# A change to a kernel

A Trainium2 kernel in raw Bass. Each change is traced through the code before it is run; then its result is given, and at the end why.

## The inputs

From the reference program:

~~~python
D_MODEL = 1024
BATCH = 1
SEQ = 256
DEPTH = 2
N_CONV_LAYERS = DEPTH // 2
N_MLA_LAYERS = DEPTH - N_CONV_LAYERS
CONV_WIDTH = 3
V_HEAD_DIM = 128
N_HEADS = D_MODEL // V_HEAD_DIM
QK_NOPE_DIM = 128
QK_ROPE_DIM = 64
KV_LORA_RANK = D_MODEL // 4
Q_LORA_RANK = 3 * D_MODEL // 8
D_FF = -(-8 * D_MODEL // (3 * 256)) * 256
ROPE_THETA = 10000.0
RMS_EPS = 1e-6
Q_BLOCK = 128
DEPTH_2 = 1
EPS = 1e-6
GRID_W = 64
D_MIX = D_MODEL
GLA_HEADS = 4
GLA_DK = 64
GLA_DV = 128
GLA_KEY_WIDTH = GLA_HEADS * GLA_DK
GLA_WIDTH = GLA_HEADS * GLA_DV
GLA_GATE_RANK = 16
GLA_GATE_NORM = 16.0
GLA_CHUNK = 64
ATT_HEADS = 8
ATT_KV_HEADS = 2
ATT_HEAD_DIM = 64
ATT_WIDTH = ATT_HEADS * ATT_HEAD_DIM
ATT_KV_WIDTH = ATT_KV_HEADS * ATT_HEAD_DIM
N_GROUPS = 8
EXPERTS_PER_GROUP = 8
N_EXPERTS = N_GROUPS * EXPERTS_PER_GROUP
TOP_K = 2
D_EXPERT = 512
MOE_BLOCK = 128
D_IN = 2336
_drawn_inputs = setup_inputs
def setup_inputs(seed=0):
    out = dict(first_inputs(seed))
    for name, value in second_inputs(seed + 1).items():
        if name != "x":
            out[name + "_2"] = value
    return out
def setup_inputs(seed=0):
    import zlib
    import numpy as np
    out = dict(_drawn_inputs(seed))
    spreads = {}
    factors = {'conv_ffn_norm_g': 3.571,
     'kv_norm_g': 6.471,
     'kv_latent_norm_g': 5.748,
     'mla_norm_g': 8.0,
     'mla_q_norm_g': 8.0,
     'mla_ffn_norm_g': 3.34,
     'gla_up_fwd_bias_2': 3.766,
     'gla_up_bwd_bias_2': 4.036,
     'gla_out_gain_2': 4.461,
     'q_norm_gain_2': 3.543,
     'k_norm_gain_2': 4.444,
     'att_out_gain_2': 4.831,
     'norm2_gain_2': 2.947,
     'b_group_2': 8.0,
     'b_expert_2': 7.219,
     'final_gain_2': 2.826}
    for name, (base, spread) in spreads.items():
        noise = np.random.default_rng([zlib.crc32(name.encode()), seed]).standard_normal(out[name].shape)
        drawn = base * np.exp(spread * noise) if base else spread * noise
        out[name] = __import__('jax').numpy.asarray(drawn.astype(out[name].dtype))
    for name, factor in factors.items():
        out[name] = (out[name] * factor).astype(out[name].dtype)
    return out
~~~

## The kernel

This version passes the check below. Parts that the changes do not touch are left out, as marked.

~~~python
import concourse.bass as bass
from concourse import mybir
import numpy as np
F32 = mybir.dt.float32
F32R = mybir.dt.float32r
I32 = mybir.dt.int32
U32 = mybir.dt.uint32
ALU = mybir.AluOpType
ACT = mybir.ActivationFunctionType
AX = mybir.AxisListType.X
P = 128
T = 256
TT = T // P
D = 1024
# ... lines 15 to 29 left out
NE = NG * EPG
DE = 512
CAP = 32
QUAD = P // CAP
BIG_NEG = -3.0e38
UNIT = 2048
# ... lines 36 to 73 left out
        at, n = CONST[name]
# ... lines 75 to 86 left out
    for tt in range(TT):
        t = tt * P + p
        row, col = (t // 64).astype(np.float32), (t % 64).astype(np.float32)
        ang = np.concatenate([row[:, None] * inv, col[:, None] * inv], axis=1).astype(np.float32)
        at = CONST["ax_cos"][0] + 32 * tt
        c[:, at:at + 32] = np.cos(ang)
        at = CONST["ax_sin"][0] + 32 * tt
# ... lines 94 to 98 left out
def program(nc, a, consts_d, out):
    sems, chained = {}, {}
    def s(name):
        name = chained.get(name, name)
        if name not in sems:
            sems[name] = nc.alloc_semaphore(name)
        return sems[name]
    stages = {}
    for kind, runs in (
            ("acc", [("cv", 3), ("ffn1", 3), ("mla", 3), ("ffn2", 2), ("mix", 2)]),
            ("sq", [("cv", 1), ("ffn1", 1), ("mla", 1), ("ffn2", 1)]),
            ("tree", [("cv", 1), ("ffn1", 1), ("mla", 1), ("ffn2", 1)]),
            ("sum", [("cv", 1), ("ffn1", 1), ("mla", 1), ("ffn2", 1)]),
            ("ssq", [("latq", 1), ("latkv", 1), ("end1", 2), ("n1", 2), ("g", 2), ("a", 1),
# ... lines 113 to 127 left out
    for sem, runs in (
            ("win_pe", [("logits", 1), ("aqT", 1), ("akT", 1), ("gscores", 1), ("kl_T", 1), ("kv", 1), ("own", 1), ("past", 1)]),
            ("win_dve", [("zt", 1), ("absx", 1), ("gqk_read", 1), ("d1d3", 1), ("qe_ke", 1), ("kl", 1), ("masked", 1), ("states", 1), ("osum", 2)]),
            ("win_act", [("qk_read", 1), ("gate_read", 1), ("softplus", 1), ("sg_read", 1), ("e", 4), ("gv_read", 1), ("klt", 1), ("past_read", 1)])):
# ... lines 132 to 135 left out
    def mark(name, n):
        sem, base = stages.get(name, (name, 0))
        return s(sem), base + n
# ... lines 139 to 147 left out
    late_consts, frow = (nc.alloc_sbuf_tensor_at(name, [P, D], F32, offset=behind + 4 * D * q) for q, name in enumerate(("late_consts", "frow")))
# ... lines 149 to 170 left out
    at = nc.lookup_mloc(x_slots).addr
    xS_hi, xS_lo, xT_hi, xT_lo = (nc.alloc_sbuf_tensor_at(name, [P, KD, T], F32R, offset=at + 4 * UNIT * q)
                                  for q, name in enumerate(("xS_hi", "xS_lo", "xT_hi", "xT_lo")))
    WORK = 14336
    work = sb("work", [P, WORK])
    h = sb("h", [P, TT, D])
    small = sb("small", [P, 248])
# ... lines 178 to 183 left out
    ps = nc.alloc_psum_tensor("ps", [P, 8, 512], F32)
# ... lines 185 to 188 left out
        at, n = CONST[name]
# ... lines 190 to 193 left out
    def wk(at, n):
        assert at + n <= WORK
        return work[:, at:at + n]
    def bank(b, n=512, at=0):
        return ps[:, b, at:at + n]
    def num(u, i=None):
        return u if i is None else i * RAW + u
    def load(sp, u, unit, i=None):
# ... lines 202 to 211 left out
    def pair_hi(act, q):
        u = U_WOUT + q
        act.wait_ge(s(f"raw_full{u % RAW}"), 16 * (u // RAW + 1))
        act.activation(pair_part(q, 0)[0], pair_part(q, 1)[1], ACT.Copy).then_inc(s("hi_done"), 1)
# ... lines 216 to 219 left out
    def split_hi(act, u, n, i=None):
# ... lines 221 to 224 left out
        act.activation(w_split[:, u % SPLIT, 0, 0:n], raw[:, u % RAW, 0:n], ACT.Copy).then_inc(s("hi_done"), 1)
# ... lines 226 to 231 left out
        at = slice(n * half, n * half + n)
# ... lines 233 to 235 left out
    def first_hi(act, half):
        at = slice(HALF_UNIT * half, HALF_UNIT * half + HALF_UNIT)
        act.wait_ge(s(("first_half", "raw_full0")[half]), 16)
        act.activation(w_split[:, 0, 0, at], raw[:, 0, at], ACT.Copy).then_inc(s(("first_hi", "hi_done")[half]), 1)
    def first_lo(dve, half):
        at = slice(HALF_UNIT * half, HALF_UNIT * half + HALF_UNIT)
# ... lines 242 to 284 left out
    def by_output(pe, u, x, ks, first=False, last_unit=False, i=None, chunks=range(KD)):
# ... lines 286 to 295 left out
    def by_token(pe, u, outs, x, chunks, k, c, n, first, last_unit, cols=None, i=None, between=None, ready=None, tiles=range(TT)):
        unit_ready(pe, u, i)
        hi, lo = weights(u, k, c)
        for tt in tiles:
# ... lines 300 to 317 left out
        for tt in range(TT):
# ... lines 319 to 361 left out
    SQ = (2048, 8448)
    SQT = 0
    def square(act, tag, q, tt):
# ... lines 365 to 367 left out
        act.activation(wk(SQ[0], D), h[:, tt, :], ACT.Square, accum_out=small[:, tt:tt + 1]).then_inc(s("all_ssq"), 1)
# ... lines 369 to 384 left out
        for tt in range(TT):
# ... lines 386 to 388 left out
    def turn_rows(pe, prev, tag, tt, ks):
        pe.wait_ge(*mark(f"{prev}_h", 1 if tt == 0 else 2 + ks[0] // 4))
# ... lines 391 to 397 left out
        for ks in (range(4), range(4, KD)):
# ... lines 399 to 443 left out
    def both_rstd_dve(dve, tag, b):
        dve.wait_ge(*mark(f"{tag}_sum", 1))
        dve.tensor_scalar(small[:, 2:4], bank(b, 2), 1.0 / D, EPS, ALU.mult, ALU.add).then_inc(s("all_mean"), 1)
        dve.wait_ge(*mark(f"{tag}_rstd", 1))
    def both_rstd_pool(pool, tag, at=4):
        pool.wait_ge(*mark(f"{tag}_mean", 1))
        pool.tensor_tensor(small[:, at:at + 2], small[:, 2:4], const("half")[:, 0:1].broadcast_to([P, 2]), ALU.pow).then_inc(s("all_rstd"), 1)
# ... lines 451 to 453 left out
        for tt in range(TT):
# ... lines 455 to 458 left out
        for tt in range(TT):
# ... lines 460 to 466 left out
    def operand_act(act, tag, psum_tag, banks, gain, dst, first=0, at=0, also=None):
# ... lines 468 to 475 left out
    def operand_dve(dve, tag, banks, gain, dst, first=0):
# ... lines 477 to 488 left out
    CONV_ORDER = (1, 2, 0)
# ... lines 490 to 522 left out
    def conv_act(act):
# ... lines 524 to 534 left out
        for j in range(JC):
# ... lines 536 to 545 left out
            act.activation(wk(CV, 512), bank(conv_bank(j, 0)), ACT.Copy).then_inc(s("cv_c"), 1)
# ... lines 547 to 631 left out
    def rows_of_tokens_act(act):
        for b in range(4):
            act.wait_ge(s("h_turned"), b + 1)
            act.activation(h[:, b // 2, 512 * (b % 2):512 * (b % 2) + 512], bank(4 + b), ACT.Copy).then_inc(s("h_rows"), 1)
    def ffn_pe(pe, n, base):
# ... lines 637 to 642 left out
        def down(u, slot_j, jj, i=None, last_block=False):
            pe.wait_ge(s(f"{t}_alo"), jj)
            x = (aT_hi[:, slot_j], aT_lo[:, slot_j])
            if n == 1:
                last = by_output(pe, u, x, [0, 1], last_unit=last_block, i=i)
            else:
                last = by_token(pe, u, ACC, x, [0, 1], 2, D, 512, False, last_block, i=i,
                                between=first_rows(pe, "ffn2", "n1") if last_block else None)
            last.then_inc(s("used"), 1)
# ... lines 652 to 738 left out
        for first, count, width in groups:
# ... lines 740 to 756 left out
    def rope_tables_dve(dve):
# ... lines 758 to 762 left out
        for tt in range(TT):
# ... lines 764 to 774 left out
        dve.tensor_scalar(ang, ang, -1.0, float(np.pi / 2), ALU.mult, ALU.add).then_inc(s("angles"), 1)
# ... lines 776 to 893 left out
        for tt in range(TT):
# ... lines 895 to 902 left out
        for half in range(2):
# ... lines 904 to 925 left out
        for half in range(2):
            out_half(3, half)
    def mla_act(act):
# ... lines 929 to 933 left out
        def latent_squares(units, b, n, at):
# ... lines 935 to 938 left out
            last.then_inc(s("all_ssq"), 1)
# ... lines 940 to 948 left out
        def queries_read(done, first, heads, b):
            act.wait_ge(*done)
            act.activation(wk(QN + T * first, T * heads), ps[:, b:b + heads // 2, :].rearrange("p b n -> p (b n)"), ACT.Copy).then_inc(s("qn_read"), 1)
        def keys_read(q, b):
            act.wait_ge(s("keys"), q + 1)
            act.activation(wk(KN + 1024 * q, 1024), ps[:, b:b + 2, :].rearrange("p b n -> p (b n)"), ACT.Copy).then_inc(s("kn_read"), 1)
        def rotated_read(half):
            act.wait_ge(s("qpe_T"), half + 1)
            act.activation(wk(QPT + 512 * half, 512), bank(half), ACT.Copy).then_inc(s("qpt"), 1)
        def head(t):
# ... lines 959 to 967 left out
            if 1 <= t <= HEADS:
# ... lines 969 to 972 left out
                act.activation(wk(PT + 384 * (v % 2), 384), bank(2, 384), ACT.Copy).then_inc(s("pt_read"), 1)
            if t >= 2:
                v = t - 2
                act.wait_ge(s("att"), v + 1)
                act.activation(xT_hi[:, v, :], bank(3, T, T * (v % 2)), ACT.Copy).then_inc(s("at_hi"), 1)
# ... lines 978 to 981 left out
        act.activation(wk(KPT, T), bank(3, T), ACT.Copy).then_inc(s("kpt"), 1)
# ... lines 983 to 985 left out
        for half in range(2):
# ... lines 987 to 1004 left out
    def mla_dve(dve):
# ... lines 1006 to 1015 left out
        for tt in range(TT):
# ... lines 1017 to 1024 left out
        for tt in range(TT):
# ... lines 1026 to 1030 left out
        for tt in range(TT):
# ... lines 1032 to 1035 left out
        def rotate(b):
# ... lines 1037 to 1039 left out
            dve.sem_inc(s("qpe"), 1)
# ... lines 1041 to 1096 left out
    def end1_dve(dve):
# ... lines 1098 to 1101 left out
        dve.tensor_scalar(small[:, 2:4], small[:, 0:2], 1.0 / D, EPS, ALU.mult, ALU.add).then_inc(s("all_mean"), 1)
        for tt in range(TT):
            dve.tensor_tensor(h[:, tt, :], h[:, tt, :], wk(GROW, D), ALU.mult).then_inc(s("gained"), 1)
# ... lines 1105 to 1108 left out
        dve.tensor_scalar(small[:, 22:24], small[:, 20:22], 1.0 / D, EPS, ALU.mult, ALU.add).then_inc(s("all_mean"), 1)
        for tt in range(TT):
# ... lines 1111 to 1114 left out
    def end1_act(act):
# ... lines 1116 to 1119 left out
        for tt in range(TT):
            act.wait_ge(s("gained"), tt + 1)
            act.activation(wk(D * tt, D), h[:, tt, :], ACT.Square, accum_out=small[:, 6 + tt:7 + tt]).then_inc(s("all_ssq"), 1)
# ... lines 1123 to 1125 left out
        pool.tensor_tensor(small[:, 24:26], small[:, 22:24], const("half")[:, 0:1].broadcast_to([P, 2]), ALU.pow).then_inc(s("all_rstd"), 1)
# ... lines 1127 to 1175 left out
        for tt in range(TT):
# ... lines 1177 to 1180 left out
    def gla_scores_pe(pe):
        pe.wait_ge(*mark("qe_ke", 1))
        pe.wait_ge(*mark("sg_read", 1))
        for d in range(2):
            for n in range(NCH):
                for r in range(2):
                    for par in range(2):
                        rows = slice(64 * par, 64 * par + 64)
# ... lines 1189 to 1202 left out
    def gla_kv_pe(pe):
        pe.wait_ge(*mark("klt", 1))
        for odd in (1, 0):
            if not odd:
                pe.wait_ge(*mark("masked", 1))
            for d, n in ((d, n) for d in range(2) for n in range(NCH) if n % 2 == odd and n != (NCH - 1, 0)[d]):
                rows = slice(64 * (n % 2), 64 * (n % 2) + 64)
# ... lines 1210 to 1220 left out
        for tt in range(TT):
# ... lines 1222 to 1226 left out
    def gla_past_pe(pe):
        for n in range(NCH):
            half = slice(64 * (n % 2), 64 * (n % 2) + 64)
            for r in range(2):
                for par in range(2):
                    rows = slice(64 * par, 64 * par + 64)
# ... lines 1233 to 1241 left out
        for tt in range(TT):
# ... lines 1243 to 1249 left out
    def win_act(act):
# ... lines 1251 to 1255 left out
        for tt in range(TT):
# ... lines 1257 to 1271 left out
        act_step(act, act.activation(blk(5), blk(3), ACT.Exp, scale=-1.0))
# ... lines 1273 to 1276 left out
        for tt in range(TT):
# ... lines 1278 to 1283 left out
        act.activation(wk(KT, T), bank(2, T), ACT.Copy).then_inc(s("akt"), 1)
        act.wait_ge(*mark("d1d3", 1))
        act.activation(blk(4), blk(2), ACT.Exp).then_inc(s("e"), 1)
        act.activation(blk(6), blk(2), ACT.Exp, scale=-1.0).then_inc(s("e"), 1)
# ... lines 1288 to 1291 left out
        for tt in range(TT):
# ... lines 1293 to 1299 left out
        for at, first, n in parts:
# ... lines 1301 to 1303 left out
        for at, first, n in parts:
# ... lines 1305 to 1311 left out
    def rope_tabs_pool(pool):
        pool.wait_ge(s("rowp"), 16 * 4)
        for kind in range(2):
            even, odd = (rowp[:, 64 * kind:64 * kind + 64].rearrange("p (c e) -> p c e", e=2)[:, :, e] for e in range(2))
# ... lines 1316 to 1330 left out
        for tt in range(TT):
# ... lines 1332 to 1336 left out
        for tt in range(TT):
# ... lines 1338 to 1407 left out
    def gla_masked_dve(dve):
        dve.wait_ge(s("mask_room"), 1)
        dve.wait_ge(*mark("gscores", 1))
        for d in range(2):
            for half in range(2):
                rows = slice(64 * half, 64 * half + 64)
                at = CONST["keep_b" if d else "keep_f"][0]
                mask = cst[rows, at:at + 64].bitcast(U32)[:, None, :].broadcast_to([64, 4, 64])
                for par in range(2):
                    dst = work[rows, A[(3, 7)[d]]:A[(3, 7)[d]] + 1024].rearrange("p (g c) -> p g c", c=2 * P)[:, :, par * P + 64 * half:par * P + 64 * half + 64]
                    src = ps[rows, 6 + par, 256 * d:256 * d + 256].rearrange("p (g c) -> p g c", c=64)
                    last = dve.copy_predicated(dst, mask, src)
        last.then_inc(s("masked"), 1)
    def gla_states_dve(dve):
# ... lines 1422 to 1425 left out
        for q in range(3):
            for d in range(2):
                n = q + 1 if d == 0 else 2 - q
                m = n - 1 if d == 0 else n + 1
                for r in range(2):
# ... lines 1431 to 1433 left out
                    else:
                        prev = wk(A[(5, 8)[d]] + 256 * (m - 1 if d == 0 else m) + DV * r, DV)
                        at = A[2] + 512 * d + T * r + CH * m + LAST[d]
                        last = dve.scalar_tensor_tensor(dst, prev, work[:, at:at + 1], added(d, m, r), ALU.mult, ALU.add)
# ... lines 1438 to 1443 left out
        for tt in range(TT):
# ... lines 1445 to 1455 left out
    def gqa_pe(pe):
        def scores(t):
            c, par = slot(t)
            rows = slice(64 * par, 64 * par + 64)
            for tt in range(TT):
                last = pe.matmul(bank(t % 2, T, T * tt), xw(QT, 1024)[rows, T * c + P * tt:T * c + P * tt + P],
                                 work[rows, KT:KT + T], start=True, stop=True, skip_group_check=True)
# ... lines 1463 to 1470 left out
        def weighted(v):
# ... lines 1472 to 1474 left out
            for tt in range(TT):
                for kk in range(TT):
                    last = pe.matmul(bank(O_BANK, AD, T * tt + AD * (v % 4)), xw(PT2 + 512 * (v % 2) + T * kk + P * tt, P),
                                     wk(AV + P * kk + AD * (v // 4), AD), start=kk == 0, stop=kk == 1, skip_group_check=True)
            last.then_inc(s("aatt"), 1)
        def w_out(q):
            by_token(pe, U_WOUT + q, ACC, oT, [2 * q, 2 * q + 1], 2, D, 512, q == 0, q == 3,
                     between=first_rows(pe, "mix", "n2") if q == 3 else None).then_inc(s("used"), 1)
        def part_out(q, tt, part):
            unit_ready(pe, U_WOUT + q)
            hi, lo = weights(U_WOUT + q, 2, D)
            cs = slice(512 * part, 512 * part + 512)
            for i, ch in enumerate((2 * q, 2 * q + 1)):
                last = passes(pe, ACC[tt][part], oT[0][:, ch, tt * P:(tt + 1) * P], oT[1][:, ch, tt * P:(tt + 1) * P],
# ... lines 1489 to 1535 left out
        for tt in range(TT):
# ... lines 1537 to 1539 left out
    def gqa_act(act):
        for t in range(AH + 1):
            if t < AH:
# ... lines 1543 to 1546 left out
                for tt in range(TT):
                    last = act.activation(xw(PB2 + 512 * (t % 2) + T * tt, T), bank(t % 2, T, T * tt), ACT.Exp,
                                          bias=small[:, m + tt:m + tt + 1], scale=AD ** -0.5,
                                          accum_out=small[:, m + 2 + tt:m + 3 + tt])
                last.then_inc(s("aexps"), 1)
            if t == 4:
                act.wait_ge(*mark("past", 1))
                act.activation(blk(0), ps[:, 6:8, :].rearrange("p b n -> p (b n)"), ACT.Copy).then_inc(s("past_read"), 1)
            if t >= 1:
# ... lines 1556 to 1559 left out
                act.activation(xw(PT2 + 512 * (v % 2), 512), bank(P_BANK), ACT.Copy).then_inc(s("apt_read"), 1)
            if t >= 7:
                pair_hi(act, t - 6)
            if t == 1:
                act.wait_ge(*mark("kl_T", 1))
                act.activation(blk(6), ps[:, 4:6, :].rearrange("p b n -> p (b n)"), ACT.Copy).then_inc(s("klt"), 1)
            if t == 4:
                for tt in range(TT):
                    act.wait_ge(*mark("osum", tt + 1))
                    for q in range(4 * tt, 4 * tt + 4):
                        last = act.activation(wk(A[2] + P * q, P), wk(OSUM + P * q, P), ACT.Square, accum_out=small[:, 64 + q:65 + q])
                    last.then_inc(s("all_ssq"), 1)
# ... lines 1572 to 1574 left out
        for tt in range(TT):
            last = act.activation(wk(A[2] + 512 * tt, 512), xw(OA + 512 * tt, 512), ACT.Square, accum_out=small[:, 164 + tt:165 + tt])
        last.then_inc(s("all_ssq"), 1)
        operand_act(act, "mo", "on_T", [(ON_BANK, 2), (ON_BANK + 1, 2)], lambda k: col("att_out", k), oT, first=4)
    def gqa_dve(dve):
# ... lines 1580 to 1623 left out
        for tt in range(TT):
            last = dve.tensor_scalar(xw(ON + 512 * tt, 512), xw(OA + 512 * tt, 512), small[:, 168 + tt:169 + tt], None, ALU.mult)
        last.then_inc(s("on"), 1)
        operand_dve(dve, "mo", [(ON_BANK, 2), (ON_BANK + 1, 2)], lambda k: col("att_out", k), oT, first=4)
# ... lines 1628 to 1632 left out
    GU, SI, AT, YS, ST = 8448, 8704, 8832, 9088, 9600
    N2 = 0
    BLK = D // QUAD
    xstat = wk(XSTAT, 1024).rearrange("p (k m) -> p k m", m=P)
    astat = [wk(AT + 128 * b, 128).rearrange("p (c j m) -> p c j m", c=2, m=CAP) for b in range(2)]
    RANK_BANK, COUNT_BANK = (0, 2), 2
    N2_SUM, N2_MEAN = 4, 6
    def residual(pe, parts):
        for j in parts:
            for tt in range(TT):
                pe.matmul(bank(4 + j, BLK, BLK * tt), ident, h[:, tt, BLK * j:BLK * j + BLK], start=tt == 0, stop=True, skip_group_check=True)
    def first_gather(pe, tt):
        pe.wait_ge(s(("sel_first", "sel")[tt]), 1)
        for half, b in enumerate((3, 1)):
            for k in range(4 * half, 4 * half + 4):
                last = pe.matmul(bank(b, P, (k % 4) * P), h[:, tt, P * k:P * k + P], sel[:, tt, :],
                                 start=tt == k % 4 == 0, stop=tt == 1, skip_group_check=True)
            if tt:
                last.then_inc(s(("x_first", "x_second")[half]), 1)
    def router_pe(pe):
        def logits(tt):
            for k in range(KD):
# ... lines 1655 to 1658 left out
                last = pe.matmul(bank(4 + tt, NG + NE), wk(XT2 + T * k + P * tt, P), wr[:, k, :], start=k == 0, stop=k == KD - 1,
                                 skip_group_check=True)
# ... lines 1661 to 1670 left out
        pe.matmul(bank(RANK_BANK[0], NE), const("before"), a0, start=True, stop=True, skip_group_check=True).then_inc(s("ranks"), 1)
        pe.matmul(bank(RANK_BANK[1], NE), const("ones"), a0, start=True, stop=False, skip_group_check=True)
# ... lines 1673 to 1676 left out
        pe.matmul(bank(RANK_BANK[1], NE), const("before"), a1, start=False, stop=True, skip_group_check=True).then_inc(s("ranks"), 1)
        residual(pe, (0,))
    def x_half(act, quad):
        act.wait_ge(s("x_first"), quad + 1)
        for k in range(4):
            last = act.activation(xstat[:, k, :], bank(3, P, P * k), ACT.Copy, scale=col("norm2", k))
        last.then_inc(s("xa"), 1)
    def router_act(act):
        def squares(tt):
# ... lines 1686 to 1688 left out
            act.activation(wk(SQ[1], D), h[:, tt, :], ACT.Square, accum_out=tiny[:, N2_SUM + tt:N2_SUM + tt + 1]).then_inc(s("all_ssq"), 1)
        def turned(tt, b):
            act.wait_ge(*mark("n2_T", 4 * tt + b + 1))
            for q in range(2):
                last = act.activation(wk(XT2 + 512 * b + T * q + P * tt, P), bank(b, P, T * q + P * tt), ACT.Copy, scale=col("norm2", 2 * b + q))
# ... lines 1694 to 1702 left out
        for tt in range(TT):
            m = 40 * tt
            act.wait_ge(s("gmax"), tt + 1)
            act.activation(wk(TMP + 16 * tt, NG), wk(LG + 72 * tt, NG), ACT.Exp, bias=small[:, m + 8:m + 9],
                           accum_out=small[:, m + 9:m + 10]).then_inc(s("gsum"), 1)
        for tt in range(TT):
# ... lines 1709 to 1711 left out
    def router_dve(dve):
        def add_part(q):
            tt, at, n = ((0, 0, D), (1, 0, 512), (1, 512, 512))[q]
# ... lines 1715 to 1718 left out
            src = ps[:, 4 + 2 * tt + at // 512:4 + 2 * tt + (at + n) // 512, :].rearrange("p b n -> p (b n)")
# ... lines 1720 to 1725 left out
        def mean(tt):
            dve.wait_ge(*mark("n2_ssq", tt + 1))
            dve.tensor_scalar(tiny[:, N2_MEAN + tt:N2_MEAN + tt + 1], tiny[:, N2_SUM + tt:N2_SUM + tt + 1], 1.0 / D, EPS, ALU.mult, ALU.add)\
                .then_inc(s("all_mean"), 1)
# ... lines 1730 to 1733 left out
        mean(0)
        add_part(2)
        turned(1, 1)
        mean(1)
# ... lines 1738 to 1768 left out
        def first_select(tt):
# ... lines 1770 to 1772 left out
            dve.tensor_tensor(sel[:, tt, :].rearrange("p (j m) -> p j m", j=QUAD), iota[:, None, 1:CAP + 1].broadcast_to([P, QUAD, CAP]),
                              wk(RANK + NE * tt, QUAD)[:, :, None].broadcast_to([P, QUAD, CAP]), ALU.is_equal)\
# ... lines 1775 to 1783 left out
    def by_tile(at, n=1):
        return small[:, 0:80].rearrange("p (t c) -> p t c", c=40)[:, :, at:at + n]
    def choices_dve(dve):
# ... lines 1787 to 1793 left out
        for tt in range(TT):
            last = dve.tensor_scalar(wk(GATE + NE * tt, NE), wk(ONE + 128 * tt, NE), by_tile(36)[:, tt, :], None, ALU.mult)
        dve_step(dve, last)
        for tt in range(TT):
# ... lines 1798 to 1802 left out
        more = T // CAP - 1
        for q in range(more):
            last = dve.tensor_scalar(small[:, 131 + q:132 + q], small[:, 130:131], float(CAP * (q + 1)), None, ALU.is_gt)
# ... lines 1806 to 1810 left out
    def round_count(eng):
        return eng.value_load(rounds_i[0:1, 0:1], min_val=1, max_val=T // CAP)
# ... lines 1813 to 1818 left out
    QUADS = NE // QUAD
    FIRST_STEP, LOOP = 6, 4
    LOOPS = (NE - 2 - FIRST_STEP) // LOOP
    DOUBLES = 3 * NE
# ... lines 1823 to 1825 left out
    RING_FROM, IN_RING = 3 * FIRST_STEP - 1, 6
    assert LOOPS * LOOP + FIRST_STEP == NE - 2 and LOOP == QUAD
# ... lines 1828 to 1836 left out
    def expert_loop(eng, r, step):
        with eng.Fori(0, LOOPS) as i:
            for q in range(FIRST_STEP, FIRST_STEP + LOOP):
                step(i * LOOP + q, r * NE + i * LOOP + q, r * QUADS + i * (LOOP // QUAD) + q // QUAD, q, True, (r, i))
    def one_step(step, r, e, more):
        i = LOOPS if e >= FIRST_STEP else 0
        step(e, r * NE + e, r * QUADS + e // QUAD, e - i * LOOP, more, (r, i))
    def slot_of(d):
# ... lines 1845 to 1850 left out
        if k in (2, 9):
            return wk(0 if k == 2 else OUT_AT, 2 * UNIT).rearrange("p (u n) -> p u n", u=2)
        if k in (3, 4):
            at = X_SLOT + (0 if k == 4 else 2 * UNIT)
            return x_slots[:, at:at + 2 * UNIT].rearrange("p (u n) -> p u n", u=2)
        at = RAW + 2 * ((U_WOUT + 1 + k - 6) % SPLIT)
        return ring[:, at:at + 2, :]
    APART_LOADS = 3
    def apart_chunk(k):
        at = (wk(XT2, D), wk(XT2 + D, D), frow[:, :], late_consts[:, :])[k]
# ... lines 1861 to 1863 left out
    def turn_of(at, d):
        r, i = at
        k = place(d)
        every = sum(place(x) == k for x in range(DOUBLES))
        ringed = k in [place(RING_FROM + x) for x in range(IN_RING)]
        return r * every + (i * (LOOP_DOUBLES // IN_RING) if ringed else 0) + sum(place(x) == k for x in range(d + 1))
    def doubles_before(at, d):
        r, i = at
        return r * DOUBLES + i * LOOP_DOUBLES + d
    def moe_sp(sp):
# ... lines 1874 to 1884 left out
        def whole(d, at):
            sp.dma_start(slot_of(d), a["moe_units"][bass.ds(at, 1)].rearrange("a p (u n) -> p (a u) n", u=2)).then_inc(landed(d), 16)
        def apart(r):
            def chunk(dst, k, n):
                sp.dma_start(dst, a["moe_units"][APART, :, D * k:D * (k + n)]).then_inc(landed(APART), 16)
            if isinstance(r, int):
                sp.wait_ge(s("rlogits"), TT)
            chunk(wk(XT2, 2 * D), 0, 2)
# ... lines 1893 to 1897 left out
            chunk(frow[:, :], 2, 1)
        def refill(r, d):
            sp.wait_ge(s("moe_read"), r * DOUBLES + last_in(d) + 1)
            whole(d, d)
        def one_round(r):
            if not isinstance(r, int):
                sp.wait_ge(s("combined"), r + 1)
# ... lines 1905 to 1918 left out
            sp.wait_ge(s("moe_read"), r * DOUBLES + (APART + 1))
            sp.dma_start(frow[:, :], a["final_gain_2"][None, :].broadcast_to([P, D])).then_inc(s("rows_loaded"), 16)
            first = RING_FROM + IN_RING
            with sp.Fori(0, (DOUBLES - 1 - first) // IN_RING) as i:
                for k in range(IN_RING):
                    sp.wait_ge(s("moe_read"), r * DOUBLES + i * IN_RING + (last_in(first + k) + 1))
                    whole(first + k, i * IN_RING + (first + k))
            sp.wait_ge(s("moe_read"), r * DOUBLES + last_in(DOUBLES - 1) + 1)
            for half, sem in ((0, landed(DOUBLES - 1)), (1, s("moe_last"))):
                sp.dma_start(slot_of(DOUBLES - 1)[:, half, :], a["moe_units"][DOUBLES - 1, :, UNIT * half:UNIT * half + UNIT]).then_inc(sem, 16)
            if isinstance(r, int):
# ... lines 1930 to 1937 stand in the diff
        def up_like(at, d, b, lane, half):
            if d == APART:
                pe.wait_ge(landed(d), at[0] * (16 * APART_LOADS) + 16 * APART_LOADS)
                w = [apart_chunk(k) for k in range(4)]
            else:
                w = double(at, d).rearrange("p u (k s c) -> p (u k) s c", k=2, s=2)
                w = [w[:, k] for k in range(4)]
            for k in range(4):
                for j in range(QUAD):
                    last = pe.matmul(ps[CAP * j:CAP * j + CAP, b, 0:BLK], xstat[:, 4 * half + k, CAP * lane:CAP * lane + CAP],
# ... lines 1948 to 1962 stand in the diff
            for k in range(4 * half, 4 * half + 4):
                for tt in range(TT):
                    last = pe.matmul(bank(b, P, (k % 4) * P), h[:, tt, P * k:P * k + P], sel[:, tt, :],
                                     start=tt == 0, stop=tt == 1, skip_group_check=True)
            last.then_inc(s(("x_first", "x_second")[half]), 1)
        def turn(E, par, b):
            pe.wait_ge(s("gu_read"), E + 1)
            pe.wait_ge(s("tsel"), E + 1)
            for c in range(2):
                pe.transpose(bank(b, P, P * c), wk(GU + P * c, P), ident)
# ... lines 1973 to 1987 stand in the diff
                pe.wait_ge(s("xa"), quad + 1)
            up_like(at, d, par, lane, 0)
            pe.wait_ge(s("y_out"), E)
            turn(E - 1, 1 - par, T_BANK)
            if q >= 2:
                combine(par)
# ... lines 1994 to 2001 left out
            down(at, d + 2, T_BANK, 1 - par)
        def one_round(r):
            g, quad = r * NE, r * QUADS
            if isinstance(r, int):
                first_gather(pe, 1)
                for tt in range(TT):
                    last = pe.matmul(bank(COUNT_BANK, NE), const("ones"), wk(AA + NE * tt, NE), start=tt == 0, stop=tt == 1, skip_group_check=True)
# ... lines 2009 to 2029 left out
            up_like(at, d, 1, QUAD - 1, 0)
            pe.wait_ge(s("y_out"), g + (NE - 1))
            turn(g + (NE - 2), 0, T_BANK)
            combine(1)
            up_like(at, d + 1, 1, QUAD - 1, 1)
            pe.wait_ge(s("a_mul"), g + (NE - 1))
# ... lines 2036 to 2049 stand in the diff
        act.activation(tiny[:, 2:3], cst[:, 0:1], ACT.Silu)
        act.sem_inc(s("y_out"), 1)
        def gu_out(at, d, par):
            act.wait_ge(s("moe_read"), doubles_before(at, d + 2))
            act.activation(wk(GU, BLK), bank(par, BLK), ACT.Copy).then_inc(s("gu_read"), 1)
        def turned(E, par, b):
            act.wait_ge(s("gu_T"), E + 1)
            act.activation(wk(ST + 256 * par, 256), bank(b, 256, 256), ACT.Copy)
            act.activation(wk(SI, 128).rearrange("p (c j m) -> p c j m", c=2, j=2),
                           bank(b, 256).rearrange("p (c s j m) -> p c s j m", c=2, s=2, j=2)[:, :, 0, :, :], ACT.Silu).then_inc(s("si"), 1)
        def y_out(at, d, par, b):
            act.wait_ge(s("moe_read"), doubles_before(at, d + 1))
            act.activation(wk(YS + BLK * par, BLK), bank(b, BLK), ACT.Copy).then_inc(s("y_out"), 1)
        def step(e, E, quad, q, more, at):
            d, par, lane = 3 * q - 1, q % 2, q % QUAD
# ... lines 2065 to 2068 left out
            y_out(at, d + 2, 1 - par, T_BANK)
        def one_round(r):
# ... lines 2071 to 2079 left out
                act.wait_ge(s("rounds"), 1)
                n = round_count(act)
            one_step(step, r, NE - 2, False)
            at, q = (r, LOOPS), NE - 1 - LOOPS * LOOP
            d = 3 * q - 1
            turned(g + (NE - 2), 0, T_BANK)
# ... lines 2086 to 2101 stand in the diff
        def column(at, e, tt, n=1):
            if isinstance(e, int):
                return wk(at + NE * tt + e, n)
            return work[:, bass.ds(e + (at + NE * tt), n)]
        def select(e, quad):
            for tt in range(TT):
                chosen = dve.tensor_tensor(sel[:, tt, :].rearrange("p (j m) -> p j m", j=QUAD),
                                           const("iota")[:, None, 1:CAP + 1].broadcast_to([P, QUAD, CAP]),
                                           column(RANK, e, tt, QUAD)[:, :, None].broadcast_to([P, QUAD, CAP]), ALU.is_equal)
# ... lines 2111 to 2115 left out
        def places(e, par):
            for tt in range(TT):
                last = dve.tensor_scalar(wk(TSEL + 256 * par + P * tt, P).rearrange("p (j m) -> p j m", j=QUAD),
                                         const("iota")[:, None, 1:CAP + 1].broadcast_to([P, QUAD, CAP]), column(RANK, e, tt), column(GATE, e, tt),
# ... lines 2120 to 2125 left out
        def a_mul(E, par, b):
            dve.wait_ge(s("si"), E + 1)
            dve.tensor_tensor(astat[par], bank(b, 256).rearrange("p (c s j m) -> p c s j m", c=2, s=2, j=2)[:, :, 1, :, :],
                              wk(SI, 128).rearrange("p (c j m) -> p c j m", c=2, j=2), ALU.mult).then_inc(s("a_mul"), 1)
        def step(e, E, quad, q, more, at):
            par, lane = q % 2, q % QUAD
# ... lines 2132 to 2137 left out
        def one_round(r):
# ... lines 2139 to 2149 left out
            if isinstance(r, int):
                dve.wait_ge(s("rounds"), 1)
                n = round_count(dve)
            one_step(step, r, NE - 2, False)
            a_mul(g + (NE - 2), 0, T_BANK)
            places(NE - 1, 1)
# ... lines 2156 to 2207 stand in the diff
            first, half = conv_unit(CONV_ORDER[0], 0)[0], UNIT // 2
            def pair_of_x(b):
                sp.dma_start(hT[:, 2 * b:2 * b + 2, :], a["x_turned"][:, 2 * b:2 * b + 2, :]).then_inc(s(f"x_loaded{b}"), 16)
            pair_of_x(0)
            sp.dma_start(raw[:, 0, 0:half], first[:, 0:half]).then_inc(s("first_half"), 16)
            pair_of_x(1)
            pair_of_x(2)
            sp.dma_start(raw[:, 0, half:UNIT], first[:, half:UNIT]).then_inc(s("raw_full0"), 16)
# ... lines 2216 to 2225 left out
            for base, n, units, first in ((U_FFN1, 1, mla_units, U_MLA), (U_FFN2, 2, win_units, U_WIN)):
# ... lines 2227 to 2231 left out
                        load(sp, base + 2 + 3 * q, ffn_unit(n, 0, j), i)
                        load(sp, base + 3 + 3 * q, ffn_unit(n, 1, j), i)
                        load(sp, base + 4 + 3 * q, ffn_unit(n, 2, i * 2 + q), i)
                load(sp, base + N_FFN - 1, ffn_unit(n, 2, JF - 1))
                for q, unit in enumerate(units):
                    load(sp, first + q, unit)
# ... lines 2238 to 2246 stand in the diff
            pool.memset(zeros[:, :].bitcast(F32), 0.0).then_inc(s("zeros"), 1)
            pool.wait_ge(s("consts_loaded"), 16)
            with nc.allow_non_contiguous_dma(reason="256 words"):
                pool.dma_start(pos_i[:, :], a["positions"][0].rearrange("(t p) -> p t", p=P)).then_inc(s("params"), 16)
            pool.dma_start(up[:, 0, :], a["gla_up_fwd_2"][0]).then_inc(s("params"), 16)
            pool.dma_start(up[:, 1, :], a["gla_up_bwd_2"][0]).then_inc(s("params"), 16)
# ... lines 2253 to 2263 left out
            pool.dma_start(wk(GROW, D), a["final_norm_g"][None, :].broadcast_to([P, D])).then_inc(s("grow"), 16)
# ... lines 2265 to 2274 left out
                pool.tensor_tensor(tiny[:, N2 + tt:N2 + tt + 1], tiny[:, N2_MEAN + tt:N2_MEAN + tt + 1], const("half")[:, 0:1], ALU.pow)\
# ... lines 2276 to 2278 left out
        def _(act):
# ... lines 2280 to 2282 left out
            act.activation(tiny[:, 2:3], zeros[:, 0:1].bitcast(F32), ACT.Square)
# ... lines 2284 to 2312 left out
def columns(w, starts, width):
    return np.stack([w[:, c:c + width].reshape(-1, P, width).transpose(1, 0, 2).reshape(P, -1) for c in starts])
def rows(w, starts, height):
    return np.stack([w[r:r + height].reshape(-1, P, w.shape[1]).transpose(1, 0, 2).reshape(P, -1) for r in starts])
def in_turn(*units):
    return np.stack(units, axis=1).reshape(-1, P, units[0].shape[2])
COLUMNS = ["conv_norm_g", "conv_w", "conv_ffn_norm_g", "kv_norm_g", "mla_norm_g", "mla_ffn_norm_g", "norm1_gain_2", "kv_latent_norm_g",
           "mla_q_norm_g", "att_out_gain_2", "gla_up_fwd_bias_2", "gla_up_bwd_bias_2", "gla_out_gain_2", "final_norm_g", "norm2_gain_2"]
def packed_weights(v):
# ... lines 2322 to 2324 left out
    out["conv_units"] = in_turn(*(columns(w, [kind * D + c for c in every(D, 256)], 256) for kind in range(3)),
                                rows(v["conv_w_out"][0], every(D, 256), 256))
    for n, name in ((1, "conv_ffn"), (2, "mla_ffn")):
        w = v[name + "_w13"][0]
        out[f"ffn{n}_units"] = in_turn(*(columns(w, [kind * DFF + c for c in every(DFF, 256)], 256) for kind in range(2)),
                                       rows(v[name + "_w2"][0], every(DFF, 256), 256))
    out["dq_units"] = rows(v["mla_w_dq"][0], every(D, 512), 512)
    out["dkv_units"] = rows(v["w_dkv"], every(D, 512), 512)
    heads = v["mla_w_uq"][0].reshape(QR, HEADS, NOPE + ROPE)
    plain, turned = heads[:, :, 0:NOPE].reshape(QR, HEADS * NOPE), heads[:, :, NOPE:].reshape(QR, HEADS * ROPE)
# ... lines 2335 to 2338 left out
    out["wo_units"] = rows(v["mla_w_o"][0], every(D, 256), 256)
    w = v["w_in_2"][0]
    out["win_gate_units"] = columns(w, [1536], 160)
    halves_of = lambda at: rows(w[:, at:at + 512], every(D, 512), 512)
    out["win_units"] = np.concatenate([columns(w, [2080], 256), halves_of(1568), columns(w, [0, 256], 256), halves_of(1024), halves_of(512)])
    out["wout_units"] = rows(v["w_out_2"][0], every(D, 256), 256)
    up = np.stack([v[name][0].reshape(NE, 4, 2, P, DE).transpose(0, 1, 3, 2, 4) for name in ("w_gate_2", "w_up_2")], axis=4)
    up = up.reshape(NE, 2, 2, P, UNIT).transpose(0, 1, 3, 2, 4).reshape(NE, 2, P, 2 * UNIT)
    down = v["w_down_2"][0].reshape(NE, 4, P, D).transpose(0, 2, 1, 3).reshape(NE, P, 2 * UNIT)
# ... lines 2348 to 2354 stand in the diff
PACKED = ["conv_w_in", "conv_w_out", "conv_ffn_w13", "conv_ffn_w2", "mla_ffn_w13", "mla_ffn_w2", "mla_w_dq", "w_dkv", "mla_w_uq",
          "w_ukv", "mla_w_o", "w_in_2", "w_out_2", "w_gate_2", "w_up_2", "w_down_2", "x"] + [name for name in COLUMNS if name != "final_norm_g"]
_INS = ["x", "positions", "conv_norm_g", "conv_w_in", "conv_w", "conv_w_out", "conv_ffn_norm_g", "conv_ffn_w13",
        "conv_ffn_w2", "kv_norm_g", "w_dkv", "kv_latent_norm_g", "w_ukv", "mla_norm_g", "mla_w_dq", "mla_q_norm_g",
        "mla_w_uq", "mla_w_o", "mla_ffn_norm_g", "mla_ffn_w13", "mla_ffn_w2", "final_norm_g", "norm1_gain_2",
        "w_in_2", "gla_up_fwd_2", "gla_up_fwd_bias_2", "gla_up_bwd_2", "gla_up_bwd_bias_2", "gla_out_gain_2",
        "q_norm_gain_2", "k_norm_gain_2", "att_out_gain_2", "w_out_2", "norm2_gain_2", "w_group_2", "b_group_2",
        "w_expert_2", "b_expert_2", "w_gate_2", "w_up_2", "w_down_2", "final_gain_2"]
def kernel(**inputs):
# ... lines 2364 to 2367 left out
    given = {name: np.asarray(inputs[name]) for name in _INS}
    units = packed_weights(given)
    for name, v in [(n, v) for n, v in given.items() if n not in PACKED] + list(units.items()):
        v = np.ascontiguousarray(v)
# ... lines 2372 to 2375 left out
    out = nc.dram_tensor("out_0", (1, T, D), F32, kind="ExternalOutput").ap()
# ... lines 2377 to 2379 left out
~~~

## The check

Each version is built for the chip and then run in the instruction-level simulator with its race detector on. The run must end, and the outputs must be finite and agree with the reference within bounds. A version can fail by a data race, a semaphore race, a deadlock, NaN or inf, wrong values, a read of memory that it has not written, or a refusal by the build. The simulator fills memory that was never written with NaN and refuses most reads of bytes that still belong to an earlier tile. The race detector takes semaphore waits and drains, with what follows from them, as order. Queue order serves between TensorE's matmuls and transposes, except in the row-tile case below; on another engine it does not order a compute instruction's write after an earlier compute instruction's read, whatever the distance. It also counts as data races, when nothing orders them, two engines on one PSUM bank and 32-partition quadrant, reads included; two matmuls from different row tiles of one tiling mode into one bank and quadrant; and two Pool instructions in which different Q7 cores both read or both write the same 16 partitions, the cores being counted from each operand's start partition. A wait on an engine's compute instruction covers its earlier compute instructions. Most reads of SBUF or PSUM bytes last written under another tensor's name are refused, padding included.

## Change 1, to the kernel above

~~~diff
--- before.py
+++ after.py
@@ -1930,8 +1930,10 @@
                 sp.wait_ge(s("rounds"), 1)
                 return round_count(sp)
         rounds(sp, one_round)
+    HALF = D // 2
     def moe_pe(pe):
         pe.sem_inc(s("combined"), 1)
+        pe.sem_inc(s("half_combined"), 1)
         def double(at, d):
             pe.wait_ge(landed(d), turn_of(at, d) * 16)
             return slot_of(d)
@@ -1948,15 +1950,19 @@
                                      w[k][:, j // 2, BLK * (j % 2):BLK * (j % 2) + BLK], start=half == k == 0, stop=half == 1 and k == 3,
                                      skip_group_check=True)
             last.then_inc(s("moe_read"), 1)
-        def down_part(w, ks, b, par):
-            for k in ks:
+        def down(at, d, b, par):
+            w = double(at, d).rearrange("p u (k c) -> p (u k) c", k=2)
+            for k in range(4):
                 for j in range(QUAD):
                     last = pe.matmul(ps[CAP * j:CAP * j + CAP, b, 0:BLK], astat[par][:, k % 2, k // 2, :], w[:, k, BLK * j:BLK * j + BLK],
                                      start=k == 0, stop=k == 3, skip_group_check=True)
+            last.then_inc(s("moe_read"), 1)
+        def last_down(w, half):
+            for k in range(4):
+                for j in range(QUAD):
+                    last = pe.matmul(ps[CAP * j:CAP * j + CAP, half, 0:P], astat[1][:, k % 2, k // 2, :], w[:, half, HALF * k + P * j:HALF * k + P * j + P],
+                                     start=k == 0, stop=k == 3, skip_group_check=True)
             return last
-        def down(at, d, b, par):
-            w = double(at, d).rearrange("p u (k c) -> p (u k) c", k=2)
-            down_part(w, range(4), b, par).then_inc(s("moe_read"), 1)
         def gather(quad, half, b):
             if half == 0:
                 pe.wait_ge(s("sel"), quad + 1)
@@ -1973,15 +1979,25 @@
             for tt in range(TT):
                 last = pe.transpose(bank(b, P, 2 * P + P * tt), wk(TSEL + 256 * par + P * tt, P), ident)
             last.then_inc(s("gu_T"), 1)
-        def combine(par, final=False):
+        def combine(par):
             for tt in range(TT):
                 for j in range(QUAD):
                     rows = slice(CAP * j, CAP * j + CAP)
                     at = ST + 256 * par + P * tt
                     last = pe.matmul(bank(4 + j, BLK, BLK * tt), work[rows, at:at + P], work[rows, YS + BLK * par:YS + BLK * par + BLK],
                                      start=False, stop=True, skip_group_check=True)
-            if final:
-                last.then_inc(s("combined"), 1)
+            return last
+        def last_combine(half, r):
+            for odd in range(2):
+                if odd:
+                    last.then_inc(s("even_blocks"), 1)
+                    pe.wait_ge(s("even_blocks"), r * 3 + (half + 2))
+                for tt, j in ((tt, j) for tt in range(TT) for j in (odd, odd + 2)):
+                    rows = slice(CAP * j, CAP * j + CAP)
+                    at = ST + 256 + P * tt
+                    last = pe.matmul(bank(4 + 2 * half + j // 2, P, BLK * tt + P * (j % 2)), work[rows, at:at + P],
+                                     work[rows, YS + BLK + P * half:YS + BLK + P * half + P], start=False, stop=True, skip_group_check=True)
+            return last
         def step(e, E, quad, q, more, at):
             d, par, lane = 3 * q - 1, q % 2, q % QUAD
             if lane == 0:
@@ -2036,14 +2052,17 @@
             turn(g + (NE - 1), 1, X_BANK)
             down(at, d + 2, T_BANK, 0)
             pe.wait_ge(s("a_mul"), g + NE)
-            w = double(at, d + 3).rearrange("p u (k c) -> p (u k) c", k=2)
-            down_part(w, range(2), 0, 1)
+            w = double(at, d + 3)
+            last_down(w, 0).then_inc(s("half_down"), 1)
             pe.wait_ge(s("y_out"), g + NE)
-            combine(0)
+            combine(0).then_inc(s("even_blocks"), 1)
+            pe.wait_ge(s("even_blocks"), r * 3 + 1)
+            pe.wait_ge(s("half_y"), r + 1)
+            last_combine(0, r).then_inc(s("half_combined"), 1)
             pe.wait_ge(s("moe_last"), r * 16 + 16)
-            down_part(w, range(2, 4), 0, 1).then_inc(s("moe_read"), 1)
+            last_down(w, 1).then_inc(s("moe_read"), 1)
             pe.wait_ge(s("y_out"), g + (NE + 1))
-            combine(1, True)
+            last_combine(1, r).then_inc(s("combined"), 1)
             return n
         rounds(pe, one_round)
     def moe_act(act):
@@ -2086,16 +2105,14 @@
             gu_out(at, d, 1)
             turned(g + (NE - 1), 1, X_BANK)
             y_out(at, d + 2, 0, T_BANK)
+            act.wait_ge(s("half_down"), r + 1)
+            act.activation(wk(YS + BLK, P), bank(0, P), ACT.Copy).then_inc(s("half_y"), 1)
             return n
-        def last_out(done):
-            act.wait_ge(s("moe_read"), done * DOUBLES)
-            act.activation(wk(YS + BLK, BLK), bank(0, BLK), ACT.Copy).then_inc(s("y_out"), 1)
         n = one_round(0)
         with act.If(n > 1):
             with act.Fori(1, n) as r:
-                last_out(r)
                 one_round(r)
-        last_out(n)
+        end_squares(act, 0, n)
         return n
     def moe_dve(dve):
         gain2 = pcol[:, ROWS["norm2"] + 4:ROWS["norm2"] + 8]
@@ -2156,52 +2173,48 @@
             a_mul(g + (NE - 1), 1, X_BANK)
             dve.tensor_scalar(wk(RANK, 2 * NE), wk(RANK, 2 * NE), -float(CAP), None, ALU.add).then_inc(s("next_ranks"), 1)
             dve.wait_ge(s("next_ranks"), r + 1)
+            dve.wait_ge(s("moe_read"), r * DOUBLES + DOUBLES)
+            dve.tensor_copy(wk(YS + BLK + P, P), bank(1, P)).then_inc(s("y_out"), 1)
             return n
         return rounds(dve, one_round)
-    HALF = D // 2
     def part_sums(tt, part):
         return ps[:, 4 + 2 * part:6 + 2 * part, BLK * tt:BLK * tt + BLK]
     def part_of(x, part):
         return x[:, HALF * part:HALF * part + HALF].rearrange("p (j n) -> p j n", j=2)
+    def end_squares(act, part, n):
+        act.wait_ge(s(("half_combined", "combined")[part]), n + 1)
+        for tt in range(TT):
+            act.activation(part_of(wk(SQ[0] + D * tt, D), part), part_sums(tt, part), ACT.Square, scale=1.0 / 32,
+                           accum_out=small[:, 2 * part + tt:2 * part + tt + 1]).then_inc(s("all_ssq"), 1)
     def end_act(act, n):
-        act.wait_ge(s("combined"), n + 1)
-        for tt in range(TT):
-            for part in range(2):
-                if (tt, part) != (0, 0):
-                    act.wait_ge(s("gained_out"), 1 if tt == 0 else 2)
-                act.activation(part_of(wk(SQ[0] + D * tt, D), part), part_sums(tt, part), ACT.Square, scale=1.0 / 32,
-                               accum_out=small[:, 2 * part + tt:2 * part + tt + 1]).then_inc(s("all_ssq"), 1)
-        act.wait_ge(*mark("end_rstd", TT))
-        act.activation(h[:, 1, HALF:D], h[:, 1, HALF:D], ACT.Copy, scale=small[:, 7:8]).then_inc(s("result_act"), 1)
-        act.wait_ge(s("result_act"), 1)
-        act.dma_start(out[0, P:T, HALF:D], h[:, 1, HALF:D]).then_inc(s("stored"), 16)
+        end_squares(act, 1, n)
+        act.wait_ge(s("gained_out"), 2)
+        for tt in range(TT):
+            act.wait_ge(*mark("end_rstd", tt + 1))
+            act.activation(h[:, tt, 0:HALF], h[:, tt, 0:HALF], ACT.Copy, scale=small[:, 6 + tt:7 + tt]).then_inc(s("result_act"), 1)
+        act.wait_ge(s("result_act"), 2)
+        act.dma_start(out[0, P:T, 0:HALF], h[:, 1, 0:HALF]).then_inc(s("stored"), 16)
     def end_pool(pool):
         for tt in range(TT):
             pool.wait_ge(*mark("end_mean", tt + 1))
             pool.tensor_tensor(small[:, 6 + tt:7 + tt], small[:, 4 + tt:5 + tt], const("half")[:, 0:1], ALU.pow).then_inc(s("all_rstd"), 1)
     def end_dve(dve, n):
-        def gained(part):
-            dve.tensor_tensor(part_of(h[:, 1, :], part), part_sums(1, part), part_of(frow[:, :], part), ALU.mult).then_inc(s("gained_out"), 1)
+        def gained(tt):
+            dve.tensor_tensor(part_of(h[:, tt, :], 0), part_sums(tt, 0), part_of(frow[:, :], 0), ALU.mult).then_inc(s("gained_out"), 1)
         def mean(tt):
-            dve.wait_ge(*mark("end_ssq", 2 * tt + 2))
+            dve.wait_ge(*mark("end_ssq", 3 + tt))
             dve.scalar_tensor_tensor(small[:, 4 + tt:5 + tt], small[:, tt:tt + 1], EPS, small[:, 2 + tt:3 + tt], ALU.add, ALU.add)                .then_inc(s("all_mean"), 1)
-        def first_rows_out(part):
-            return dve.scalar_tensor_tensor(part_of(h[:, 0, :], part), part_sums(0, part), small[:, 6:7], part_of(frow[:, :], part),
-                                            ALU.mult, ALU.mult)
         dve.wait_ge(s("rows_loaded"), n * 16)
-        dve.wait_ge(s("combined"), n + 1)
-        gained(1)
-        dve.wait_ge(*mark("end_ssq", 1))
-        gained(0)
-        mean(0)
-        dve.wait_ge(*mark("end_rstd", 1))
-        dve.wait_ge(*mark("end_ssq", 3))
-        first_rows_out(0)
-        mean(1)
-        first_rows_out(1).then_inc(s("result"), 1)
-        dve.wait_ge(s("gained_out"), 2)
-        dve.wait_ge(*mark("end_rstd", 2))
-        dve.tensor_scalar(h[:, 1, 0:HALF], h[:, 1, 0:HALF], small[:, 7:8], None, ALU.mult).then_inc(s("result"), 1)
+        dve.wait_ge(*mark("end_ssq", 2))
+        for tt in range(TT):
+            gained(tt)
+        for tt in range(TT):
+            mean(tt)
+        dve.wait_ge(*mark("end_ssq", 4))
+        for tt in range(TT):
+            dve.wait_ge(*mark("end_rstd", tt + 1))
+            dve.scalar_tensor_tensor(part_of(h[:, tt, :], 1), part_sums(tt, 1), small[:, 6 + tt:7 + tt], part_of(frow[:, :], 1),
+                                     ALU.mult, ALU.mult).then_inc(s("result"), 1)
     with nc.Block() as block:
         @block.sync
         def _(sp):
@@ -2238,9 +2251,11 @@
             for q in range(2):
                 load_pair(sp, q, wout_units[q])
             moe_sp(sp)
-            for tt, width in ((0, D), (1, HALF)):
+            for tt, first in ((0, 0), (1, HALF)):
                 sp.wait_ge(s("result"), tt + 1)
-                sp.dma_start(out[0, P * tt:P * tt + P, 0:width], h[:, tt, 0:width]).then_inc(s("stored"), 16)
+                if tt == 0:
+                    sp.wait_ge(s("result_act"), 1)
+                sp.dma_start(out[0, P * tt:P * tt + P, first:D], h[:, tt, first:D]).then_inc(s("stored"), 16)
             sp.wait_ge(s("stored"), 48)
         @block.gpsimd
         def _(pool):
@@ -2348,7 +2363,8 @@
     stream = [up[0, 0], up[0, 1]]
     for e in range(1, NE):
         stream += [up[e, 0], up[e, 1], down[e - 1]]
-    out["moe_units"] = np.stack(stream + [down[NE - 1]])
+    last = v["w_down_2"][0, NE - 1].reshape(4, P, 2, D // 2).transpose(1, 2, 0, 3).reshape(P, 2 * UNIT)
+    out["moe_units"] = np.stack(stream + [last])
     out["x_turned"] = v["x"][0].T.reshape(KD, P, T).transpose(1, 0, 2)
     out["columns"] = np.concatenate([v[name].reshape(-1, P) for name in COLUMNS]).T
     return out
~~~

### Trace

1. The hunks, in order.
- `HALF` moves up. `half_combined` starts at 1.
- `down` absorbs `down_part`. `last_down(w, half)` writes bank `half`, columns 0:128.
- `combine` returns its last matmul. `last_combine` writes banks 4..7 in even and odd passes, with `even_blocks`.
- The PE tail of `one_round` uses `half_down`, `half_y`, `half_combined`, `moe_read` and `combined`.
- ACT: the tail copies bank 0 to YS+256..383. `last_out` goes and `end_squares(act, 0, n)` comes.
- DVE: the tail waits for `moe_read`, copies bank 1 to YS+384..511 and increments `y_out`.
- The end stage is rewritten (small 0:8, h, frow), the stores are re-split, and the last double is repacked.

2. Packing. `reshape(4, P, 2, D // 2).transpose(1, 2, 0, 3)` gives [p, half, k, c]. In `w[:, half, HALF * k + P * j ...]` the largest end is 512*3+128*3+128 = 2048 = UNIT. `astat[1][:, k % 2, k // 2, :]` is the old k order. Quadrant j therefore holds output columns 512*half+128*j onwards. The SP still loads half 0 on `landed(DOUBLES - 1)` and half 1 on `moe_last`. `last_down(w, 0)` reads only half 0 and `last_down(w, 1)` follows `moe_last`. This closes.

3. Destination of `last_combine`. Column 512*half+128*j lies in 256-block 2*half+j//2 at offset 128*(j%2). The code writes `bank(4 + 2 * half + j // 2, P, BLK * tt + P * (j % 2))`. For half=1, j=3, tt=1 that is bank 7, columns 384..511, which is right. The YS columns are YS+256+128*half and ST is at parity 1, written by `turned(g + (NE - 1), 1, X_BANK)` before `si`, then `a_mul`, which PE awaits. The residual has already set the bits over both 256-column parts, so `start=False` adds.

4. Do row tiles collide? `combine(0)` puts row tile j in bank 4+j. `last_combine(0)` even puts tile 0 in bank 4 and tile 2 in bank 5, where tile 1 was. `even_blocks >= 3r+1` stands between them. The odd pass puts tile 1 in bank 4 and tile 3 in bank 5, after a wait for 3r+2. Half 1 even puts tile 0 in 6 and tile 2 in 7; `combine(0)` had tiles 2 and 3 there, already waited for. The odd pass waits for 3r+3. That is three increments a round: r=0 gives 1,2,3; r=1 gives 4,5,6; r=7 gives 22,23,24. In the next round the SP waits for `combined >= r + 1` before it loads any of that round's doubles, the first of which PE needs before its combines. Closed.

5. Banks 0 and 1. Bank 0 was free for the old last down. Bank 1 held the last expert's gate and up; `turn` waits `gu_read` E+1, so ACT has read it before `last_down(w, 1)`. Each j clears only its own quadrant. ACT reads bank 0 after `half_down`, and PE waits `half_y` before going on. DVE reads bank 1 after `moe_read` (r+1)*192, and PE waits `y_out` g+65 before any next round. No two engines share a bank.

6. YS reuse. Its parity-1 reader is the `combine(1)` issued before `last_down(w, 0)`; matmuls complete in order and the wait on `half_down` covers it. DVE's copy has the later `moe_read`. The next ACT write there waits on a `moe_read` count of the next round, which PE reaches only after `y_out` g+65. Closed.

7. Does `y_out` with two incrementers race? It starts at 1 and ACT brings it to g+64. DVE's increment needs `moe_read` from `last_down(w, 1)`, which PE issues after `wait_ge(s("y_out"), g + NE)`. ACT's next one needs a next-round `moe_read`, issued after PE saw g+65. So each threshold has one meeting increment.

8. Deadlock? DVE's new wait needs `last_down(w, 1)`, which needs `a_mul` (earlier on DVE), `half_y`, ACT's `y_out` and `moe_last`. `half_y` needs only `half_down`. ACT's final wait, `half_combined >= n+1`, is met by 1+n increments, and PE never waits for ACT after it except for values already given. For n=1 the value is 2. There is no cycle.

9. ACT lost `wait_ge(s("moe_read"), done * DOUBLES)` ahead of a further round. `gu_out` has its own `moe_read` wait, `turned` waits `gu_T`, and `x_half` waits `x_first`, all issued by PE later in its order. The start of ACT's round is left out.

10. `end_squares(act, 0, n)` now runs beside `last_down(w, 1)`. It reads banks 4 and 5 while PE is in 1, then 6 and 7, so there is no bank conflict. It writes work[2048:2560] and work[3072:3584], and small[0:2]. One slot, k=2, is `wk(0, 2 * UNIT)` = work[0:4096]. Is the last double there? If it were, w[:, 1] would be work[2048:4096], overwritten while PE or the `moe_last` DMA uses it. d=191 is RING_FROM + 174 = 17 + 6*29, so it shares the place of d=17 if the ring has period 6. The body of `place` is left out, so this cannot be decided from printed lines. Any other double in k=2 has already been read, since `half_combined` comes after all of them. ST, YS and TSEL are either above 8448 or read before (YS at 9088, ST at 9600). A risk, not a finding.

11. End counts. `all_ssq` gets part 0 twice, then part 1 twice: four, as before. DVE waits for 2, then `gained` reads banks 4 and 5, which ACT has left; ACT and PE are in 6 and 7. `gained` overwrites h[:, tt, 0:512]; the gathers and residual that read h precede `half_combined` on PE. `mean(tt)` waits 3+tt and adds small[tt] and small[2+tt], the two partial sums of that tile. After count 4 DVE reads banks 6 and 7, and ACT has finished there. `frow` is covered by `rows_loaded`.

12. Scaling and stores. ACT waits `gained_out` 2 and `end_rstd` tt+1, then scales h[:, tt, 0:512]. DVE writes h[:, tt, 512:1024] from PSUM times rstd times gain. The SP stores tile 0 after `result` 1 and `result_act` 1, then tile 1 columns 512 on after `result` 2. ACT stores tile 1 columns 0:512 after `result_act` 2. Three stores give 48. All of the output is written once.

13. Build matters. `end_squares` is defined before the block calls `moe_act`. The new operands are fp32, and ACT and DVE may read PSUM. Four semaphores are added against the 256 on the core, of which some are reserved; the full list is left out.

14. Weighing. Row-tile order, banks, semaphore thresholds, packing and final stores all close. The riskiest access is the early square write at work[2048:3584]; what orders it after every other slot use is `half_combined`, and only an unseen placement of the last double could break it. The forecast is a pass, with a data race as the residual risk.

Verdict before the run: it passes the check (chance of passing: 79 in 100).

### Result

The version passed the check.

## Why change 1 passed

A near version failed with a data race:

~~~text
PsumBankConflict: PSUM bank conflict (core 0): PE WRITE(ps) and the earlier PE WRITE(ps) both use PSUM bank 5, partitions 0-31, and nothing orders them: the earlier instruction is PE instruction #9077 and engine PE is only synchronized with PE instructions through #9071. PSUM collision: two Tensor Engine matmuls from different row tiles (stationary operands at SBUF partitions 32 and 64, tiling mode 32x128) write the same PSUM bank quadrant (partitions 0-127 and 0-127) without ordering. The PE array runs different row tiles of one tiling mode concurrently; on trn2 this is NRT error 1004 (PSUM_COLLISION) at 4 or more fp32 columns per matmul and silently wrong sums at 1-2 columns.
[cut]
~~~

From that version to this one:

~~~diff
--- before.py
+++ after.py
@@ -1985,11 +1985,12 @@
                     rows = slice(CAP * j, CAP * j + CAP)
                     at = ST + 256 * par + P * tt
-                    pe.matmul(bank(4 + j, BLK, BLK * tt), work[rows, at:at + P], work[rows, YS + BLK * par:YS + BLK * par + BLK],
-                              start=False, stop=True, skip_group_check=True)
+                    last = pe.matmul(bank(4 + j, BLK, BLK * tt), work[rows, at:at + P], work[rows, YS + BLK * par:YS + BLK * par + BLK],
+                                     start=False, stop=True, skip_group_check=True)
+            return last
         def last_combine(half, r):
             for odd in range(2):
                 if odd:
                     last.then_inc(s("even_blocks"), 1)
-                    pe.wait_ge(s("even_blocks"), r * 2 + (half + 1))
+                    pe.wait_ge(s("even_blocks"), r * 3 + (half + 2))
                 for tt, j in ((tt, j) for tt in range(TT) for j in (odd, odd + 2)):
                     rows = slice(CAP * j, CAP * j + CAP)
@@ -2055,5 +2056,6 @@
             last_down(w, 0).then_inc(s("half_down"), 1)
             pe.wait_ge(s("y_out"), g + NE)
-            combine(0)
+            combine(0).then_inc(s("even_blocks"), 1)
+            pe.wait_ge(s("even_blocks"), r * 3 + 1)
             pe.wait_ge(s("half_y"), r + 1)
             last_combine(0, r).then_inc(s("half_combined"), 1)
~~~

The likeliest place to break was the change of row tile inside one PSUM bank. Before the change, row tile `j` always wrote bank `4 + j`. `last_combine` instead writes bank `4 + 2 * half + j // 2`. In `last_combine(0, r)`, tile 2 (stationary rows from 64) goes to bank 5, where `combine(0)` has just put tile 1 (rows from 32).

The near version left nothing between those two: its only `even_blocks` wait stood between the even and odd passes. `y_out` is awaited before `combine(0)`, and `half_y` follows `half_down`, which is also issued earlier. Its message names bank 5 and stationary partitions 32 and 64, which fits this pair; that the earlier write is `combine(0)` at j=1 is likely.

The passing version has `combine(0).then_inc(s("even_blocks"), 1)` and `pe.wait_ge(s("even_blocks"), r * 3 + 1)`. With three increments a round, the later waits become `r * 3 + (half + 2)`; with the new first wait the thresholds are 1, 2, 3 in round 0, so each is met only by its own predecessor.

The deciding rule comes from the message and from the Trainium skill's PSUM page: matmuls from different row tiles of one tiling mode may not write one bank and quadrant unordered, and software must order them.

On a chip. No chip run of this version is shown, and a pass in the simulator leaves that open.

The trace in hindsight. The forecast was right. Step 4 decided it: it placed tile 2 in bank 5, "where tile 1 was", found the wait for 3r+1, and counted three increments a round; recounted, round 7 gives 22, 23, 24. Step 10 left open whether the early squares in work[2048:2560] and work[3072:3584] meet the last double, since the body of `place` is left out; the pass shows that the detector found no conflict there in this run. Step 9 (start of ACT's round) and step 13 (semaphore list) also touched left-out lines. The pass settles step 13; it settles step 9 only if the simulated run entered a second round, which is not shown. Rounds beyond those that the test's inputs need are not shown as run.

To carry over. If an increment is added to a shared semaphore, recount every threshold per round.
